# A change to a kernel

A Trainium2 kernel in raw Bass. Each change is traced through the code before it is run; then its result is given, and at the end why.

## The inputs

From the reference program:

~~~python
D_MODEL = 1024
BATCH = 1
SEQ = 512
DEPTH = 2
DEC_BATCH = 8
DEC_SEQ = 4
PAST_LEN = 4096
PAGE_SIZE = 128
GDN_HEADS = 4
GDN_DK = 128
GDN_DV = 128
GLA_HEADS = 4
GLA_DK = 64
GLA_DV = 128
GLA_GATE_RANK = 16
GLA_GATE_NORMALIZER = 16.0
SSD_HEADS = 8
SSD_HEADDIM = 64
SSD_GROUPS = 2
SSD_DSTATE = 128
CONV_WIDTH = 4
CHUNK = 64
D_FF = 2816
N_BRANCHES = 3
NORM_EPS = 1e-6
GDN_QK = GDN_HEADS * GDN_DK
GDN_V = GDN_HEADS * GDN_DV
GDN_CONV_DIM = 2 * GDN_QK + GDN_V
GLA_QK = GLA_HEADS * GLA_DK
GLA_V = GLA_HEADS * GLA_DV
SSD_INNER = SSD_HEADS * SSD_HEADDIM
SSD_BC = SSD_GROUPS * SSD_DSTATE
SSD_CONV_DIM = SSD_INNER + 2 * SSD_BC
IN_SIZES = (GDN_CONV_DIM, GDN_V, GDN_HEADS, GDN_HEADS,
            GLA_QK, GLA_QK, GLA_V, GLA_V, GLA_GATE_RANK,
            SSD_INNER, SSD_CONV_DIM, SSD_HEADS,
            N_BRANCHES * D_MODEL)
D_IN = sum(IN_SIZES)
kernel_name = 'hybrid_gdn_gla_ssd_macaron_step'
~~~

The reference program's inputs, by name, type and shape:

~~~text
x_prompt: float32 [1, 512, 1024]
x_sample: float32 [8, 4, 1024]
state_gdn_conv: float32 [2, 8, 3, 1536]
state_gdn: float32 [2, 8, 4, 128, 128]
state_gla: float32 [2, 8, 4, 64, 128]
state_ssd_conv: float32 [2, 8, 3, 1024]
state_ssd: float32 [2, 8, 8, 64, 128]
ffn1_norm_pre: float32 [2, 1024]
ffn1_norm_post: float32 [2, 1024]
ffn1_w_gate: float32 [2, 1024, 2816]
ffn1_w_up: float32 [2, 1024, 2816]
ffn1_w_down: float32 [2, 2816, 1024]
mix_norm_pre: float32 [2, 1024]
mix_norm_post: float32 [2, 1024]
w_in: float32 [2, 1024, 8224]
b_merge: float32 [2, 3, 1024]
gdn_conv_w: float32 [2, 1536, 4]
gdn_A_log: float32 [2, 4]
gdn_dt_bias: float32 [2, 4]
gdn_norm: float32 [2, 128]
gla_gate_up: float32 [2, 16, 256]
gla_gate_bias: float32 [2, 256]
gla_norm: float32 [2, 128]
ssd_conv_w: float32 [2, 1024, 4]
ssd_conv_b: float32 [2, 1024]
ssd_A_log: float32 [2, 8]
ssd_dt_bias: float32 [2, 8]
ssd_D: float32 [2, 8]
ssd_norm: float32 [2, 512]
w_br_gdn: float32 [2, 512, 1024]
w_br_gla: float32 [2, 512, 1024]
w_br_ssd: float32 [2, 512, 1024]
w_out: float32 [2, 1024, 1024]
ffn2_norm_pre: float32 [2, 1024]
ffn2_norm_post: float32 [2, 1024]
ffn2_w_gate: float32 [2, 1024, 2816]
ffn2_w_up: float32 [2, 1024, 2816]
ffn2_w_down: float32 [2, 2816, 1024]
~~~

## The kernel

This version passes the check below. Parts that the changes do not touch are left out, as marked.

~~~python
from contextlib import ExitStack
import concourse.bass as bass
import numpy as np
from concourse import mybir
P = 128
D_MODEL, DEPTH, D_FF = 1024, 2, 2816
SEQ, DEC_BATCH, DEC_SEQ = 512, 8, 4
# ... lines 8 to 13 stand in the diff
C = 128
CHUNKS = SEQ // C
STEPS = CHUNKS + 1
HEADS = 4
SSD_HEADS = 8
GDN_SCALE, GLA_SCALE = 128 ** -0.5, 64 ** -0.5
GLA_NORMALIZER = 16.0
CONV = 4
LEVELS, SAMPLE_LEVELS = 7, 2
GQ, GK, GV, GZ = 0, 4, 8, 12
LQ, LK, LV, LG = 16, 18, 20, 24
SZ, SX, SB, SC = 28, 32, 36, 38
# ... lines 26 to 40 left out
UPS, DOWNS = 2 * KF, 3 * KD
FFN_BLOCKS = UPS + DOWNS
B_FFN1, B_PROJ = 0, FFN_BLOCKS
B_MERGE = B_PROJ + 4 + 40
B_OUT = B_MERGE + 6 * KD
B_FFN2 = B_OUT + KD
BLOCKS = B_FFN2 + FFN_BLOCKS
RAW, SPLIT = 4, 2
DOWN_K = (8, 8, 6)
# ... lines 50 to 52 left out
MULT, ADD, SUB, MIN, MAX = ALU.mult, ALU.add, ALU.subtract, ALU.min, ALU.max
# ... lines 54 to 60 left out
        self.layer, self.n, self.states, self.levels = layer, n, states, levels
# ... lines 62 to 77 left out
FIRST = 0
# ... lines 79 to 84 left out
def trunk(nc, io):
    ctx = ExitStack()
    with ctx:
        base = -(-nc.sbuf_base // 64) * 64
        def at(name, offset, shape, dt=F32):
            return nc.alloc_sbuf_tensor_at(name, shape, dt, offset=base + offset)
        def sem(name):
            return ctx.enter_context(nc.semaphore(name))
        TB = T * 4
# ... lines 94 to 100 left out
        RING = place[0]
        raw = put("raw", [P, RAW, KD, P])
        wh = put("wh", [P, SPLIT, KD, P], F32R)
        wl = put("wl", [P, SPLIT, KD, P], F32R)
        cst = put("cst", [P, NCONST])
        prm = put("prm", [P, NPRM])
        rstd = put("rstd", [P, T])
        RSTD_POST = place[0]
        rstd_post = put("rstd_post", [P, T])
        nega = put("nega", [P, 1])
        cw = put("cw", [P, 16])
        cb = put("cb", [P, 4])
        bm = put("bm", [P, 6])
        R = place[0]
        assert base + R + 68 * TB <= nc.sbuf_usable_end, (base + R + 68 * TB, nc.sbuf_usable_end)
        def row(name, r, shape, dt=F32, more=0):
# ... lines 117 to 122 stand in the diff
        sil, prod = row("sil", 60, [P, 2, T]), row("prod", 62, [P, 2, T])
        proj = row("proj", 16, [P, TILES, T])
        PADW = 3 + SEQ + DEC_BATCH * (3 + DEC_SEQ)
        CW = PADW - 3
        pad = row("pad", 60, [P, 4, PADW])
        cacc = row("cacc", 57, [P, 2, PADW])
        cs_in = row("cs_in", 65, [P, CONV_TILES, DEC_BATCH, 3])
        cs_p = row("cs_p", 66, [P, CONV_TILES, 3])
        cs_s = row("cs_s", 66, [P, CONV_TILES, DEC_BATCH, 3], more=256)
        assert 4 * 4 * PADW <= 5 * TB and 2 * 4 * PADW <= 3 * TB
        sp, se, sl = (row(s, 16 + SX + i, [P, T]) for i, s in enumerate(("sp", "se", "sl")))
        cm = at("cm", RSTD_POST, [P, T])
# ... lines 135 to 145 left out
        gla_sample = dict(
            {n: at(f"t_{n}", RING + 17408 + 1024 * i, [P, 256]) for i, n in enumerate("gk a kt".split())},
            vt=at("t_vt", RING + 26624, [P, 512]),
            **{n: at(f"t_{n}", RING + 28672 + 256 * i, [P, 2 * SAMPLE]) for i, n in enumerate("bt eb er qs qe kd ks".split())},
            dl=at("t_dl", RING + 30464, [P, SAMPLE_LEVELS, 2 * SAMPLE]),
            att=at("t_att", RING + 30976, [P, HEADS * SAMPLE]),
            rc=at("t_rc", R + 58 * TB, [P, SAMPLE]), vc=at("t_vc", R + 58 * TB + 128, [P, 4 * SAMPLE]),
# ... lines 153 to 155 left out
        gla_prompt = dict(
            dl=at("l_dl", F0, [P, LEVELS, 256]),
# ... lines 158 to 160 left out
            rc=at("l_rc", R + 58 * TB, [P, P]))
# ... lines 162 to 172 left out
        nsq = row("nsq", 0, [P, 4, T])
        nrs = [row(f"nrs{i}", r, [P, 4, T]) for i, r in enumerate((12, 4, 20))]
        nt = [row(f"nt{i}", r, [P, 4, T]) for i, r in enumerate((8, 8, 16))]
        oh = [row(f"oh{i}", 16 + r, [P, 4, T], F32R) for i, r in enumerate((GV, LG, SX))]
        ol = [row(f"ol{i}", 16 + r, [P, 4, T], F32R) for i, r in enumerate((GZ, SB, SZ))]
        mh, ml = row("mh", 16 + GQ, [P, KD, T], F32R), row("ml", 16 + LQ, [P, KD, T], F32R)
        sg, mt_, mac = row("sg", 60, [P, 2, T]), row("mt", 62, [P, 1, T]), row("mac", 63, [P, 2, T])
        ps = ctx.enter_context(nc.psum_tensor("ps", [P, 8, 512], F32))
        ident, tri, rev = (cst[:, a:a + P] for a in (IDENT, TRI, REV))
        ones = cst[:, ONES:ONES + P]
        epsc = cst[:, EPSC:EPSC + 1]
        def pair(slot):
# ... lines 185 to 190 stand in the diff
        raw_full = [sem(f"raw_full{i}") for i in range(RAW)]
        hi_done, lo_done = sem("hi_done"), sem("lo_done")
        blk_done = sem("blk_done")
        sq_ready, sum_ready, ln_ready, rstd_ready = (sem(s) for s in ("sq_ready", "sum_ready", "ln_ready", "rstd_ready"))
        x_tmp, x_done = sem("x_tmp"), sem("x_done")
        hf_ready, hh_ready, hl_ready = sem("hf_ready"), sem("hh_ready"), sem("hl_ready")
# ... lines 197 to 212 stand in the diff
        st_in = [sem(f"st_in{b}") for b in range(3)]
        st_prompt, st_out = sem("st_prompt"), sem("st_out")
        n_ = {s: sem("o_" + s) for s in ("yz", "sq", "ss", "ln", "rs", "t", "tz", "hi", "lo")}
        sg_done, mac_tmp, mac_done, mh_done, ml_done, bm_ready = (
            sem(s) for s in ("sg_done", "mac_tmp", "mac_done", "mh_done", "ml_done", "bm_ready"))
        saved = sem("saved")
        def value(eng, v):
            eng.compute_val(v)
            eng.wait_ge(started, 1)
            return v
        def further(eng, v):
            eng.compute_val(v)
            eng.wait_ge(loaded, 32)
            return v
        block = ctx.enter_context(nc.Block())
        @block.sync
        def _(sp_):
            sp_.dma_start(cst[:], io["cst"]).then_inc(loaded, 16)
            sp_.dma_start(x[:], io["x"].rearrange("p (k t) -> p k t", k=KD)).then_inc(loaded, 16)
            def blocks(layer, first, i, nks, source):
                for j, nk in enumerate(nks):
                    sp_.wait_ge(lo_done, value(sp_, layer * BLOCKS + i * len(nks) + (first + j + 1)))
                    sp_.dma_start(raw[:, j % RAW, 0:nk, :], source(j)).then_inc(raw_full[j % RAW], 16)
            def tiles(name, index):
                return io[name][bass.ds(index, 1)].rearrange("a p (k m) -> p (a k) m", m=P)
            def ffn(layer, which, first):
# ... lines 239 to 241 left out
                k0 = np.cumsum((0,) + DOWN_K)
# ... lines 243 to 246 left out
            def save_prompt_states(layer):
                for name, cols, live in (("gdn", 512, gs), ("gla", 256, ls), ("ssd", 512, ss_)):
                    sp_.dma_start(io["out_p_" + name][bass.ds(layer, 1)].rearrange("a p n -> (a p) n"), live[:, 0:cols]).then_inc(st_prompt, 16)
# ... lines 250 to 272 left out
                       lambda j: tiles("narrow", layer)[:, 2 * j:2 * j + 2, :])
# ... lines 274 to 292 left out
        def _(pool):
            def blocks(layer, first, i, nks):
                for j, nk in enumerate(nks):
                    src = raw[:, j % RAW, 0:nk, :].rearrange("p k m -> p (k m)")
# ... lines 297 to 299 left out
                    pool.wait_ge(raw_full[j % RAW], value(pool, layer * (BLOCKS // RAW * 16) + i * (turns * 16) + 16 * ((first + j) // RAW + 1)))
                    pool.wait_ge(blk_done, further(pool, layer * BLOCKS + i * len(nks) + (first + j + 1)))
                    pool.tensor_scalar(hi, src, 1.0, 1.0, MULT, MULT).then_inc(hi_done, 1)
                    pool.wait_ge(hi_done, value(pool, layer * BLOCKS + i * len(nks) + (first + j + 1)))
                    pool.tensor_tensor(lo, src, hi.bitcast(F32), SUB).then_inc(lo_done, 1)
# ... lines 305 to 320 left out
        def _(pe):
            pe.wait_ge(loaded, 32)
            def products(j, slot, ks, moving, start, stop, ready=None):
                for n, k in enumerate(ks):
                    if ready:
                        ready(n)
                    mh_, ml_ = moving(n)
                    a, b = start and n == 0, stop and n == len(ks) - 1
                    halves_of = [(ps[:, 2 * slot + h, 0:HALF], slice(h * HALF, (h + 1) * HALF)) for h in range(2)]
                    for out, c in halves_of:
                        pe.matmul(out, wh[:, j % SPLIT, k, :], mh_[:, c], start=a, stop=False)
                    for out, c in halves_of:
                        pe.matmul(out, wh[:, j % SPLIT, k, :], ml_[:, c], start=False, stop=False)
                    for out, c in halves_of:
                        last = pe.matmul(out, wl[:, j % SPLIT, k, :], mh_[:, c], start=False, stop=b)
                return last
# ... lines 337 to 342 stand in the diff
                return ready
            def h_tiles(k):
                return hh[:, k, :], hl[:, k, :]
            def add_squares(src, start=False, stop=False):
                for h in range(2):
                    last = pe.matmul(ps[:, 6 + h, 0:HALF], ones, src[:, h * HALF:(h + 1) * HALF],
                                     start=start, stop=stop, skip_group_check=True)
                return last
            def eps_first():
                for h in range(2):
                    pe.matmul(ps[:, 6 + h, 0:HALF], ones, cst[:, EPSROW:EPSROW + 1].to_broadcast([P, HALF]),
                              start=True, stop=False, skip_group_check=True)
            def pre_stats(layer, stage):
                for k in range(KD):
                    pe.wait_ge(sq_ready, value(pe, layer * (6 * KD) + (stage * KD + k + 1)))
                    if k == 0:
# ... lines 359 to 374 stand in the diff
                            pe.wait_ge(sq_ready, value(pe, layer * (6 * KD) + i * 4 + (stage * KD + m)))
                            add_squares(sq[:, m - 1, :])
                    pe.wait_ge(sq_ready, value(pe, layer * (6 * KD) + i * 4 + (stage * KD + 4)))
                    add_squares(sq[:, 3, :], stop=True).then_inc(sum_ready, 1)
                turn(FIRST)
                with pe.Fori(1, 2) as i:
                    turn(i)
            def ffn(layer, which, first):
# ... lines 383 to 391 stand in the diff
                def ready(k):
                    if k in (0, KF - 2):
# ... lines 394 to 400 stand in the diff
                    cst[:, TRI_S:TRI_S + 32], cst[:, REV_S:REV_S + 32])
                pe.wait_ge(both["cc"], value(pe, step.once + 1))
                pe.transpose(ps[0:n, 2, 0:P], cc[:, 0:n], ident).then_inc(both["tmp"], 1)
                yield
                pe.wait_ge(both["tm"], value(pe, step.once + 1))
# ... lines 406 to 408 left out
                pe.wait_ge(g_["sq"], value(pe, step.once + 1))
# ... lines 410 to 419 left out
            def gdn(step):
# ... lines 421 to 429 left out
                pe.wait_ge(g_["qk"], value(pe, o + 1))
# ... lines 431 to 443 left out
                def through_state(bank, h, src):
                    c = slice(h * n, (h + 1) * n)
                    return pe.matmul(ps[:, bank, c], s_of(h, 0), src[:, c], start=(h == 0), stop=(bank == 3),
                                     skip_group_check=True)
# ... lines 448 to 545 left out
            def gla(step):
# ... lines 547 to 594 left out
                for h in range(HEADS):
                    r = slice(64 * (h % 2), 64 * (h % 2) + 64)
                    g = h // 2
                    for b in range(step.states):
                        s_b = ls[r, g * P:(g + 1) * P] if step.prompt else gla_states[r, b // 2, b % 2, g * P:(g + 1) * P]
                        pe.matmul(ps[:, 4 + h % 2, g * n + b * w_:g * n + (b + 1) * w_], s_b,
                                  L["qe"][r, g * n + b * w_:g * n + (b + 1) * w_], start=(b == 0), stop=False,
                                  skip_group_check=True)
# ... lines 603 to 627 left out
            def ssd(step):
# ... lines 629 to 657 left out
                for h in range(SSD_HEADS):
                    r = slice(64 * (h % 2), 64 * (h % 2) + 64)
                    t = h // 2
                    for b in range(step.states):
                        s_b = ss_[:, h * 64:(h + 1) * 64] if step.prompt else ssd_states[:, b, h * 64:(h + 1) * 64]
                        pe.matmul(ps[r, 6, t * n + b * w_:t * n + (b + 1) * w_], s_b,
                                  S["ce"][:, h * n + b * w_:h * n + (b + 1) * w_], start=(b == 0), stop=False,
                                  skip_group_check=True)
# ... lines 666 to 708 left out
            with pe.Fori(0, DEPTH) as layer:
                ffn(layer, 0, B_FFN1)
                pre_stats(layer, 2)
                for j in range(4):
                    product(layer, B_PROJ, 0, j, 4, 0, 2, lambda k: h_tiles(2 * j + k), j == 0, j == 3,
                            ready=lambda k: h_split(layer, 1)(2 * j + k))
# ... lines 715 to 727 left out
                pe.wait_ge(n_["ln"], value(pe, layer * 3 + 3))
                def merge(i):
                    for u in range(6):
                        pe.wait_ge(sg_done, value(pe, layer * 24 + i * 6 + (u + 1)))
                        product(layer, B_MERGE, i, 2 * u, 12, 2 * u % 4, 6, h_tiles, True, False,
                                ready=h_split(layer, 2) if i is FIRST and u == 0 else None)
                        pe.wait_ge(mac_done, value(pe, layer * 24 + i * 6 + (u + 1)))
                        pe.wait_ge(lo_done, value(pe, layer * BLOCKS + i * 12 + (B_MERGE + 2 * u + 2 + RAW)))
                        if i is FIRST and u == 0:
                            h_split(layer, 2)(KD - 1)
                        if i is FIRST and u < 2:
                            pe.wait_ge(n_["lo"], value(pe, layer * 3 + (u + 2)))
                        products(2 * u + 1, 2 * u % 4, (0, 1), lambda n: h_tiles(6 + n), False, True)
                        products(2 * u + 1, (2 * u + 1) % 4, range(2, 6), lambda k, u=u: (oh[u % 3][:, k, :], ol[u % 3][:, k, :]),
                                 True, True).then_inc(blk_done, 1)
                merge(FIRST)
                with pe.Fori(1, KD // 2) as i:
                    merge(i)
                def ready(k):
                    if k in (0, KD - 1):
# ... lines 748 to 754 stand in the diff
            act.wait_ge(loaded, 32)
            def rsqrt_stats(layer, stage, out):
                act.preload_act_table_set(LN_EXP)
                act.wait_ge(sum_ready, value(act, layer * SUMS[-1] + SUMS[stage]))
                act.activation(halves(out[:, :]), ps[:, 6:8, 0:HALF], ACT.Ln, scale=1.0 / D_MODEL).then_inc(ln_ready, 1)
                act.wait_ge(ln_ready, value(act, layer * 6 + (stage + 1)))
                act.activation(out[:, :], out[:, :], ACT.Exp, scale=-0.5).then_inc(rstd_ready, 1)
# ... lines 762 to 768 stand in the diff
                    act.activation(sq[:, k, :], x[:, k, :], ACT.Square).then_inc(sq_ready, 1)
                rsqrt_stats(layer, stage, rstd)
                split_h(layer, number)
# ... lines 772 to 792 stand in the diff
                return a[:, 0:k * n].rearrange("p (k t) -> p k t", k=k)
            def common(step):
                n, o = step.n, step.once
                act.wait_ge(g_["oc"], value(act, o + 1))
                act.activation(view(sq8, 8, n), proj[:, GQ:GQ + 8, step.cols], ACT.Square).then_inc(g_["sq"], 1)
                act.wait_ge(both["tmp"], value(act, o + 1))
                act.activation(tm[0:n, :], ps[0:n, 2, 0:P], ACT.Copy).then_inc(both["tm"], 1)
                yield
                act.wait_ge(both["cum"], value(act, o + 1))
                act.activation(br[:, 0:n], ps[:, 3, 2 * P:2 * P + n], ACT.Copy).then_inc(both["br"], 1)
                act.activation(gc[0:n, :], ps[0:n, 3, 0:P], ACT.Copy).then_inc(both["gc"], 1)
                act.activation(rg[0:n, ROW_A:ROW_A + 4], ps[0:n, 3, P + ROW_A:P + ROW_A + 4], ACT.Exp)
                act.activation(rg[0:n, ROW_DT:ROW_DT + 8], ps[0:n, 3, P + ROW_DT:P + ROW_DT + 8], ACT.Exp).then_inc(both["rg"], 1)
# ... lines 806 to 808 left out
                act.activation(rs8[:, 0:8 * n].rearrange("p (b c) -> p b c", c=w), ps[:, 0:8 * n // w, 0:w], ACT.Ln,
                               bias=epsc).then_inc(g_["ln"], 1)
                act.wait_ge(g_["ln"], value(act, o + 1))
                act.activation(rs8[:, 0:8 * n], rs8[:, 0:8 * n], ACT.Exp, scale=-0.5).then_inc(g_["rs"], 1)
                yield
            def gdn(step):
                n, o = step.n, step.once
                act.wait_ge(g_["bc"], value(act, o + 1))
                act.activation(eg[:, 0:4 * n], ps[:, 2, 0:4 * n], ACT.Exp).then_inc(g_["eg"], 1)
                yield
                act.wait_ge(g_["d"], value(act, o + 1))
                act.activation(dd[0:n, 0:4 * n], dd[0:n, 0:4 * n], ACT.Exp).then_inc(g_["dx"], 1)
                yield
                yield
                def turned():
                    act.wait_ge(g_["rtt"], value(act, o + 1))
                    act.activation(rr[0:n, :], ps[0:n, 3 if step.prompt else 2, :], ACT.Copy).then_inc(g_["r"], 1)
                act.wait_ge(g_["xtt"], value(act, o + 1))
                act.activation(xx[0:n, 0:4 * n], ps[0:n, 0, 0:4 * n], ACT.Copy).then_inc(g_["xi"], 1)
                yield
                for l in range(step.levels - 1):
                    act.wait_ge(g_["p"], value(act, step.solve + l + 1))
                    act.activation(pp[0:n, 0:4 * n], ps[0:n, 0, 0:4 * n], ACT.Copy).then_inc(g_["pc"], 1)
# ... lines 832 to 841 left out
                act.activation(uu[0:n, :], ps[0:n, 1, :], ACT.Copy).then_inc(g_["u"], 1)
# ... lines 843 to 847 left out
                act.activation(proj[:, GV:GV + 4, step.cols], view(out, 4, n), ACT.Copy).then_inc(g_["oc"], 1)
                yield
                if not step.prompt:
                    for h in range(HEADS):
                        yield
# ... lines 853 to 862 stand in the diff
                act.activation(L["eb"][:, 0:2 * n], ps[:, 5, 0:2 * n], ACT.Exp)
                act.activation(L["er"][:, 0:2 * n], ps[:, 5, 2 * n:4 * n], ACT.Exp).then_inc(l_["bt"], 1)
                yield
                act.wait_ge(l_["vtp"], value(act, o + 1))
                act.activation(L["vt"][0:n, :], ps[0:n, 4, :], ACT.Copy).then_inc(l_["vt"], 1)
                yield
                act.wait_ge(l_["kdp"], value(act, o + 1))
                act.activation(L["kt"][0:n, :], ps[0:n, 5, 0:256], ACT.Copy).then_inc(l_["kt"], 1)
                act.wait_ge(l_["dl"], value(act, o + 1))
                d = L["dl"][:, 0:step.levels, 0:2 * n]
                act.activation(d, d, ACT.Abs).then_inc(l_["d1"], 1)
                yield
                act.wait_ge(l_["d1"], value(act, o + 1))
                act.activation(d, d, ACT.Exp, scale=-1.0).then_inc(l_["d2"], 1)
# ... lines 877 to 884 left out
                last.then_inc(l_["oc"], 1)
# ... lines 886 to 888 left out
            def ssd(step):
# ... lines 890 to 893 left out
                act.activation(view(S["xbc"], 8, n), proj[:, SX:SX + 8, step.cols], ACT.Copy).then_inc(s_["st"], 1)
                act.wait_ge(s_["bc"], value(act, o + 1))
                act.activation(S["ea"][:, 0:8 * n].rearrange("p (b c) -> p b c", b=2), ps[:, 6:8, 0:4 * n], ACT.Exp).then_inc(s_["ea"], 1)
                yield
                act.wait_ge(s_["d"], value(act, o + 1))
                act.activation(S["dd"][0:n, 0:8 * n], S["dd"][0:n, 0:8 * n], ACT.Exp).then_inc(s_["dx"], 1)
# ... lines 900 to 904 left out
            def branch_norms(layer):
                def squares(number, b):
# ... lines 907 to 910 left out
                    src = proj[:, (GV, LV, SX)[b]:(GV, LV, SX)[b] + 4, :]
# ... lines 912 to 919 left out
                def exp(number, b):
# ... lines 921 to 923 left out
                def high(number, b):
                    act.wait_ge(n_["tz"], value(act, layer * 3 + (number + 1)))
                    act.activation(oh[b][:, :, :], nt[number][:, :, :], ACT.Copy).then_inc(n_["hi"], 1)
# ... lines 927 to 938 left out
            def project(layer):
# ... lines 940 to 943 left out
                def conv_group(i, first, tile, number):
                    def silu(j):
# ... lines 946 to 949 left out
                        act.activation(proj[:, t, SEQ:T].rearrange("p k (b s) -> p (k b) s", s=DEC_SEQ),
                                       by_batch(cacc[:, j % 2, 3 + SEQ:PADW])[:, :, 0:DEC_SEQ],
                                       ACT.Silu, bias=cb[:, j:j + 1]).then_inc(csil_done, 1)
                    for j in range(4):
# ... lines 954 to 960 left out
                        act.activation(s[:, :, 3:], b[:, SEQ - HALF:HALF].rearrange("p (b s) -> p b s", s=DEC_SEQ),
                                       ACT.Copy).then_inc(evict_done, 1)
# ... lines 963 to 965 left out
                def direct_group(i, first, tile, func):
                    for j in range(4):
                        block_in(i, first, j)
                        act.activation(proj[:, bass.ds(i * 4 + (tile + j), 1), :].rearrange("p k (a t) -> p (k a) t", a=2),
                                       pair(j), func).then_inc(evict_done, 1)
                act.wait_ge(blk_done, value(act, layer * BLOCKS + (B_PROJ + 4 + SPLIT)))
                act.activation(halves(proj[:, SMALL, :]), pair(0), ACT.Copy).then_inc(small_done, 1)
                act.wait_ge(cs_loaded, value(act, layer * 16 + 16))
                act.wait_ge(pad_zero, further(act, layer + 1))
                with act.Fori(0, 3) as i:
                    conv_group(i, 0, GQ, 0)
                with act.Fori(0, 2) as i:
                    direct_group(i, 3, LQ, ACT.Copy)
                narrow_columns(layer)
                with act.Fori(0, 2) as i:
                    conv_group(i, 5, SX, 12)
                for group, tile in ((7, GZ), (8, LG), (9, SZ)):
                    direct_group(0, group, tile, ACT.Silu)
# ... lines 984 to 994 stand in the diff
                ffn(layer, 0, B_FFN1)
                act.wait_ge(prm_in, value(act, layer * 16 + 16))
                pre_norm(layer, 2, 1)
                act.wait_ge(hl_ready, value(act, layer * (4 * KD) + 2 * KD))
                act.dma_start(cs_in[:, :, :, :].rearrange("p t b c -> p (t b c)"),
                              io["in_conv"][bass.ds(layer, 1)].rearrange("a p n -> (a p) n")).then_inc(cs_loaded, 16)
                project(layer)
                act.preload_act_table_set(LN_EXP)
                with act.Fori(0, CHUNKS) as c:
# ... lines 1004 to 1008 left out
                with act.Fori(0, KD // 2) as i:
                    for u in range(6):
                        if u == 0:
                            act.wait_ge(bm_ready, value(act, layer * 4 + i + 1))
                        act.wait_ge(blk_done, further(act, layer * BLOCKS + i * 12 + (B_MERGE + 2 * u + 2 + SPLIT)))
                        act.wait_ge(mac_done, further(act, layer * 24 + i * 6 + (u + 1)))
                        act.activation(halves(sg[:, u % 2, :]), pair(2 * u % 4), ACT.Sigmoid,
                                       bias=bm[:, u % 3 * 2 + u // 3:u % 3 * 2 + u // 3 + 1]).then_inc(sg_done, 1)
                        if u % 3 == 2:
                            act.wait_ge(mac_done, value(act, layer * 24 + i * 6 + (u + 3)))
                            act.activation(mh[:, bass.ds(i * 2 + u // 3, 1), :].rearrange("p k t -> p (k t)"),
                                           mac[:, u // 3, :], ACT.Copy).then_inc(mh_done, 1)
                reduce_out(layer, 3, B_OUT, 1)
# ... lines 1022 to 1041 stand in the diff
                    if k:
                        low(layer, number, k - 1)
                low(layer, number, KD - 1)
            def pre_norm(layer, stage, number, wcol):
                dve.wait_ge(rstd_ready, value(dve, layer * 6 + (stage + 1)))
                dve.wait_ge(x_done, further(dve, layer * (3 * KD) + (stage // 2 * KD + 1)))
                split_in(layer, number, wcol)
            def post_norm(layer, stage, wcol, scale):
                q = stage // 2
                dve.wait_ge(rstd_ready, value(dve, layer * 6 + (stage + 1)))
# ... lines 1052 to 1054 left out
                for k in range(KD):
                    dve.wait_ge(x_tmp, value(dve, layer * (3 * KD) + (q * KD + k + 1)))
                    dve.scalar_tensor_tensor(out=x[:, k, :], in0=f[:, k, :], scalar=scale, in1=x[:, k, :],
                                             op0=MULT, op1=ADD).then_inc(x_done, 1)
            def ffn(layer, which, first, wpre, wpost):
                pre_norm(layer, 4 * which, 3 * which, wpre)
# ... lines 1061 to 1074 stand in the diff
                    c0 = layer * CONV_TILES + i * 4 + number
                    dve.wait_ge(csil_done, value(dve, c0 + 2))
                    dve.tensor_copy(cw[:, :], prm[:, bass.ds(i * 16 + (CONVW + 4 * number), 16)])
                    dve.tensor_copy(cb[:, :], prm[:, bass.ds(i * 4 + (CONVB + number), 4)]).then_inc(cw_ready, 1)
                    dve.wait_ge(cw_ready, value(dve, layer * 5 + i + (number // 4 + 1)))
                    for j in range(4):
                        dve.wait_ge(evict_done, value(dve, layer * 40 + i * 4 + (4 * first + j + 5)))
# ... lines 1082 to 1097 left out
                with dve.Fori(0, 3) as i:
                    conv_group(i, 0, 0)
                narrow_columns(layer)
                with dve.Fori(0, 2) as i:
                    conv_group(i, 5, 12)
            def narrow_columns(layer):
                dve.wait_ge(small_done, value(dve, layer + 1))
                dve.wait_ge(narrow["alog"], further(dve, layer + 1))
# ... lines 1106 to 1112 stand in the diff
                dve.wait_ge(narrow["sp"], value(dve, layer * 2 + 2))
                dve.tensor_copy(cm[96:128, :], sp[64:96, :]).then_inc(narrow["dt"], 1)
                dve.wait_ge(narrow["beta"], value(dve, layer + 1))
                dve.wait_ge(narrow["dt"], further(dve, layer + 1))
            def view(a, k):
                return a.rearrange("p (k t) -> p k t", k=k)
# ... lines 1119 to 1126 left out
            def common(step):
                n, o = step.n, step.once
                dve.wait_ge(g_["oc"], value(dve, o + 1))
# ... lines 1130 to 1140 left out
            def gdn(step):
# ... lines 1142 to 1145 left out
                dve.scalar_tensor_tensor(out=view(qn[:, 0:w], 4), in0=proj[:, GQ:GQ + 4, step.cols], scalar=GDN_SCALE,
                                         in1=view(rs8[:, 0:w], 4), op0=MULT, op1=MULT).then_inc(g_["qk"], 1)
                dve.wait_ge(g_["bc"], value(dve, o + 1))
                dve.wait_ge(g_["eg"], further(dve, o + 1))
                dve.wait_ge(g_["qk"], further(dve, o + 1))
# ... lines 1151 to 1165 left out
                dve.tensor_tensor(att[0:n, 0:w], ps[0:n, 1, 0:w], dd[0:n, 0:w], MULT).then_inc(g_["at"], 1)
# ... lines 1167 to 1211 left out
                else:
# ... lines 1213 to 1219 left out
                    def add(h):
                        dve.wait_ge(g_["su"], value(dve, step.update + h + 1))
                        dve.wait_ge(g_["sm"], further(dve, step.layer * HEADS + h + 1))
# ... lines 1223 to 1226 left out
                    for h in range(HEADS):
# ... lines 1228 to 1232 left out
                        dve.tensor_tensor(s, s, each(eg[:, h * n + 3:(h + 1) * n:4], P), MULT).then_inc(g_["sm"], 1)
# ... lines 1234 to 1236 left out
            def gla(step):
# ... lines 1238 to 1240 left out
                dve.wait_ge(l_["oc"], value(dve, o + 1))
                dve.wait_ge(l_["s"], further(dve, o + 1))
                if not step.prompt:
                    dve.wait_ge(s_["s"], further(dve, o + 1))
                dve.tensor_copy(L["rc"][96:128, 0:n], proj[96:128, SMALL, step.cols]).then_inc(l_["rc"], 1)
                dve.tensor_copy(view(L["vc"][:, 0:4 * n], 4), proj[:, LV:LV + 4, step.cols]).then_inc(l_["vc"], 1)
                dve.memset(L["att"][0:n, 0:4 * n], 0.0)
                dve.wait_ge(l_["z"], value(dve, o + 1))
                dve.tensor_tensor(L["z"][0:n, :], ps[0:n, 4, 0:256], prm[0:n, GLAB:GLAB + 256], ADD).then_inc(l_["zt"], 1)
# ... lines 1250 to 1256 stand in the diff
                dve.tensor_scalar(L["gk"][0:n, :], L["gk"][0:n, :], 1.0 / GLA_NORMALIZER, None, MULT).then_inc(l_["gk"], 1)
                yield
                dve.wait_ge(l_["bt"], value(dve, o + 1))
                dve.wait_ge(l_["qk"], further(dve, o + 1))
                dve.tensor_tensor(L["qe"][:, 0:w], L["qs"][:, 0:w], L["eb"][:, 0:w], MULT)
                dve.tensor_tensor(L["kd"][:, 0:w], L["ks"][:, 0:w], L["er"][:, 0:w], MULT).then_inc(l_["qe"], 1)
# ... lines 1263 to 1268 left out
                    last = dve.tensor_tensor(by_block(L["dl"][:, l, 0:w], m), b,
                                             b[:, :, m:m + 1].to_broadcast([P, w // (2 * m), 2 * m]), SUB)
                last.then_inc(l_["dl"], 1)
                yield
                dve.wait_ge(l_["d2"], value(dve, o + 1))
# ... lines 1274 to 1278 left out
                last.then_inc(l_["ml"], 1)
                yield
                for l in range(step.levels + 1):
                    dve.wait_ge(l_["at"], value(dve, step.score + l + 1))
                    if l:
                        dve.wait_ge(l_["cp"], further(dve, step.score + l))
# ... lines 1285 to 1288 left out
                    last.then_inc(l_["cp"], 1)
# ... lines 1290 to 1292 left out
                if step.prompt:
                    dve.wait_ge(l_["su"], value(dve, step.update + 1))
# ... lines 1295 to 1315 left out
                        dve.tensor_tensor(vexp[0:n, :, :], over(L["vt"][0:n, h * P:(h + 1) * P], 8),
                                          each(cst[0:n, BMASK:BMASK + 8], P), MULT).then_inc(l_["ve"], 1)
                        s = heads_states(h)
                        decay = L["eb"][r, g * n + 3:(g + 1) * n:4].rearrange("p (t e o) -> p t e o", e=2, o=1)
                        dve.tensor_tensor(s, s, decay.to_broadcast([64, 4, 2, P]), MULT).then_inc(l_["sm"], 1)
# ... lines 1321 to 1415 left out
            with dve.Fori(0, DEPTH) as layer:
# ... lines 1417 to 1434 left out
                with dve.Fori(0, KD // 2) as i:
# ... lines 1436 to 1439 left out
                    for u in range(6):
# ... lines 1441 to 1444 left out
                        dst = mac[:, k, :] if r == 0 else mt_[:, 0, :]
# ... lines 1446 to 1485 left out
    out["narrow"] = tiles(small)
# ... lines 1487 to 1567 left out
~~~

## The check

Each version is built for the chip and then run in the instruction-level simulator with its race detector on. The run must end, and the outputs must be finite and agree with the reference within bounds. A version can fail by a data race, a semaphore race, a deadlock, NaN or inf, wrong values, a read of memory that it has not written, or a refusal by the build. The simulator fills memory that was never written with NaN and refuses most reads of bytes that still belong to an earlier tile.

## Change 1, to the kernel above

~~~diff
--- before.py
+++ after.py
@@ -8,6 +8,9 @@
 SAMPLE = DEC_BATCH * DEC_SEQ
 T = SEQ + SAMPLE
 HALF = T // 2
+NEAR = 90
+FAR = HALF - NEAR
+WIDE = HALF + NEAR
 KD = D_MODEL // P
 KF = D_FF // P
 EPS = 1e-6
@@ -117,6 +120,7 @@
             return at(name, R + r * TB + more, shape, dt)
         hh, hl = row("hh", 0, [P, KD, T], F32R), row("hl", 8, [P, KD, T], F32R)
         ah, al = row("ah", 16, [P, KF, T], F32R), row("al", 38, [P, KF, T], F32R)
+        hx, ax = row("hx", 0, [P, KD, 2 * T], F32R), row("ax", 16, [P, KF, 2 * T], F32R)
         f = row("f", 60, [P, KD, T])
         hf = row("hf", 60, [P, KD, T])
         sq = row("sq", 0, [P, KD, T])
@@ -185,6 +189,22 @@
             return ps[:, 2 * slot:2 * slot + 2, 0:HALF]
         def halves(ap):
             return ap.rearrange("p (a t) -> p a t", a=2)
+        def high_of(flat):
+            return flat[:, 0:2 * WIDE].rearrange("p (a t) -> p a t", a=2)[:, :, NEAR:WIDE]
+        def near_of(flat):
+            return flat[:, 0:2 * WIDE].rearrange("p (a t) -> p a t", a=2)[:, :, 0:NEAR]
+        def far_of(flat):
+            return flat[:, 2 * WIDE:2 * T].rearrange("p (a t) -> p a t", a=2)
+        def join(eng, slot, dst):
+            flat = ps[:, :, :].rearrange("p b c -> p (b c)")
+            near = ps[:, 3 * slot:3 * slot + 2, 0:2 * NEAR].rearrange("p a (e t) -> p a t e", e=2)
+            eng.reduce_sum(dst[:, :, 0:NEAR], near, axis=mybir.AxisListType.X)
+            for h in range(2):
+                a = (3 * slot + h) * 512 + 2 * NEAR
+                apart = (3 * slot + 2) * 512 + h * FAR - a
+                both_ = flat[:, a:a + 2 * apart].rearrange("p (e t) -> p t e", e=2)[:, 0:FAR, :]
+                last = eng.reduce_sum(dst[:, h, NEAR:HALF], both_, axis=mybir.AxisListType.X)
+            return last
         started = sem("started")
         loaded = sem("loaded")
         prm_in = sem("prm_in")
@@ -197,16 +217,17 @@
         sil_done, prod_done = sem("sil_done"), sem("prod_done")
         ah_done, al_done = sem("ah_done"), sem("al_done")
         out_done = sem("out_done")
+        gate_whole, up_whole = sem("gate_whole"), sem("up_whole")
         evict_done, small_done = sem("evict_done"), sem("small_done")
         pad_zero, tap, conv_done, csil_done = (sem(s) for s in ("pad_zero", "tap", "conv_done", "csil_done"))
         cs_loaded, cs_saved, cw_ready = sem("cs_loaded"), sem("cs_saved"), sem("cw_ready")
-        narrow = {s: sem("n_" + s) for s in ("alog", "z", "abs", "exp", "ln", "sp", "beta", "dt")}
+        narrow = {s: sem("n_" + s) for s in ("alog", "z", "ln", "sp", "beta", "dt")}
         both = {s: sem("r_" + s) for s in "cc tmp tm cum gc rg br".split()}
         g_ = {s: sem("g_" + s) for s in (
             "xx qx xtt bc d dx brb sq ss ln rs qk kk kt eg kg at atb xi kd al p pc q x "
             "tb sk rt rtt r up u o oc su sm s ue").split()}
         l_ = {s: sem("l_" + s) for s in (
-            "rc z zt a1 a2 a3 g1 gk b bt qk qe dl d1 d2 ml at cp vc vtp vt kdp kt o oc ve su sm s").split()}
+            "rc z zt a g1 gk b bt qk qe dl d1 d2 ml at cp vc vtp vt kdp kt o oc ve su sm s").split()}
         s_ = {s: sem("s_" + s) for s in (
             "bc d dx sa st tr ea ce att xd xe bt y yc xe2 su sm s").split()}
         zeroed = sem("zeroed")
@@ -337,6 +358,28 @@
             def product(layer, first, i, j, per, slot, nk, moving, start=True, stop=True, ready=None):
                 pe.wait_ge(lo_done, value(pe, layer * BLOCKS + i * per + (first + j + 1 + RAW)))
                 products(j, slot, range(nk), moving, start, stop, ready).then_inc(blk_done, 1)
+            def wide_product(layer, first, i, j, per, slot, nk, moving, start=True, stop=True, ready=None):
+                pe.wait_ge(lo_done, value(pe, layer * BLOCKS + i * per + (first + j + 1 + RAW)))
+                for k in range(nk):
+                    if ready:
+                        ready(k)
+                    flat, w = moving(k), wh[:, j % SPLIT, k, :]
+                    a, b = start and k == 0, stop and k == nk - 1
+                    def high():
+                        for h in range(2):
+                            pe.matmul(ps[:, 3 * slot + h, 0:WIDE], w, flat[:, h * WIDE:(h + 1) * WIDE], start=a, stop=b,
+                                      skip_group_check=True)
+                        return pe.matmul(ps[:, 3 * slot + 2, 0:2 * FAR], w, flat[:, 2 * WIDE:2 * T], start=a, stop=b,
+                                         skip_group_check=True)
+                    def low():
+                        for h in range(2):
+                            last = pe.matmul(ps[:, 3 * slot + h, NEAR:WIDE], wl[:, j % SPLIT, k, :],
+                                             flat[:, h * WIDE + NEAR:(h + 1) * WIDE], start=False, stop=False,
+                                             skip_group_check=True)
+                        return last
+                    for part in (high, low) if a else (low, high):
+                        last = part()
+                last.then_inc(blk_done, 1)
             def h_split(layer, number):
                 def ready(k):
                     pe.wait_ge(hl_ready, value(pe, layer * (4 * KD) + (number * KD + k + 1)))
@@ -359,16 +402,16 @@
                         eps_first()
                     last = add_squares(sq[:, k, :], stop=(k == KD - 1))
                 last.then_inc(sum_ready, 1)
-            def reduce_out(layer, stage, first, nks, moving, ready):
+            def reduce_out(layer, stage, first, nks, moving, ready, multiply):
                 per = len(nks)
                 k0 = np.cumsum((0,) + tuple(nks))
                 def turn(i):
                     for m in range(4):
                         pe.wait_ge(out_done, value(pe, layer * (3 * KD) + i * 4 + (stage // 2 * KD + m + 1)))
                         for b, nk in enumerate(nks):
-                            product(layer, first, i, per * m + b, 4 * per, m % 2, nk,
-                                    lambda k, b=b: moving(k0[b] + k), b == 0, b == per - 1,
-                                    ready=(lambda k, b=b: ready(k0[b] + k)) if i is FIRST and m == 0 else None)
+                            multiply(layer, first, i, per * m + b, 4 * per, m % 2, nk,
+                                     lambda k, b=b: moving(k0[b] + k), b == 0, b == per - 1,
+                                     ready=(lambda k, b=b: ready(k0[b] + k)) if i is FIRST and m == 0 else None)
                         if i is FIRST and m == 0:
                             eps_first()
                         if m:
@@ -383,9 +426,9 @@
                 pre_stats(layer, 4 * which)
                 def up(i):
                     for j in range(4):
-                        pe.wait_ge(prod_done if j % 2 else sil_done, value(pe, layer * (2 * KF) + i * 2 + (which * KF + j // 2 + 1)))
-                        product(layer, first, i, j, 4, j, KD, h_tiles,
-                                ready=h_split(layer, 3 * which) if i is FIRST and j == 0 else None)
+                        pe.wait_ge(up_whole if j % 2 else gate_whole, value(pe, layer * (2 * KF) + i * 2 + (which * KF + j // 2 + 2)))
+                        wide_product(layer, first, i, j, 4, j % 2, KD, lambda k: hx[:, k, :],
+                                     ready=h_split(layer, 3 * which) if i is FIRST and j == 0 else None)
                 up(FIRST)
                 with pe.Fori(1, KF // 2) as i:
                     up(i)
@@ -394,7 +437,7 @@
                         pe.wait_ge(al_done, value(pe, layer * (2 * KF) + (which * KF + KF - (0 if k else 2))))
                     if k == 0:
                         pe.wait_ge(sil_done, further(pe, layer * (2 * KF) + (which * KF + KF - 1 + 2)))
-                reduce_out(layer, 4 * which + 1, first + UPS, DOWN_K, lambda k: (ah[:, k, :], al[:, k, :]), ready)
+                reduce_out(layer, 4 * which + 1, first + UPS, DOWN_K, lambda k: ax[:, k, :], ready, wide_product)
             def common(step):
                 n = step.n
                 tri_n, rev_n = (tri, rev) if step.prompt else (
@@ -748,7 +791,7 @@
                         pe.wait_ge(ml_done, value(pe, layer * KD + (KD if k else KD - 1)))
                     if k == 0:
                         pe.wait_ge(sg_done, further(pe, layer * 24 + 25))
-                reduce_out(layer, 3, B_OUT, (KD,), lambda k: (mh[:, k, :], ml[:, k, :]), ready)
+                reduce_out(layer, 3, B_OUT, (KD,), lambda k: (mh[:, k, :], ml[:, k, :]), ready, product)
                 ffn(layer, 1, B_FFN2)
         @block.scalar
         def _(act):
@@ -762,7 +805,8 @@
             def split_h(layer, number):
                 for k in range(KD):
                     act.wait_ge(hf_ready, value(act, layer * (4 * KD) + (number * KD + k + 1)))
-                    act.activation(hh[:, k, :], hf[:, k, :], ACT.Copy).then_inc(hh_ready, 1)
+                    act.activation(high_of(hx[:, k, :]) if number in (0, 3) else halves(hh[:, k, :]), halves(hf[:, k, :]),
+                                   ACT.Copy).then_inc(hh_ready, 1)
             def pre_norm(layer, stage, number):
                 for k in range(KD):
                     act.wait_ge(x_done, value(act, layer * (3 * KD) + ((stage // 2 - 1) * KD + k + 2 if stage else 1)))
@@ -772,21 +816,24 @@
             def reduce_out(layer, stage, first, per):
                 with act.Fori(0, 2) as i:
                     for m in range(4):
-                        act.wait_ge(blk_done, value(act, layer * BLOCKS + i * (4 * per) + (first + per * m + per + SPLIT)))
-                        act.activation(sq[:, m, :].rearrange("p (a t) -> p a t", a=2), pair(m % 2), ACT.Square).then_inc(sq_ready, 1)
-                        act.activation(f[:, bass.ds(i * 4 + m, 1), :].rearrange("p k (a t) -> p (k a) t", a=2),
-                                       pair(m % 2), ACT.Copy).then_inc(out_done, 1)
+                        if stage == 3:
+                            act.wait_ge(blk_done, value(act, layer * BLOCKS + i * (4 * per) + (first + per * m + per + SPLIT)))
+                        else:
+                            act.wait_ge(out_done, value(act, layer * (3 * KD) + i * 4 + (stage // 2 * KD + m + 1 + SPLIT)))
+                        whole = f[:, bass.ds(i * 4 + m, 1), :].rearrange("p k (a t) -> p (k a) t", a=2)
+                        act.activation(halves(sq[:, m, :]), pair(m % 2) if stage == 3 else whole, ACT.Square).then_inc(sq_ready, 1)
+                        if stage == 3:
+                            act.activation(whole, pair(m % 2), ACT.Copy).then_inc(out_done, 1)
                 rsqrt_stats(layer, stage, rstd_post)
             def ffn(layer, which, first):
                 pre_norm(layer, 4 * which, 3 * which)
                 with act.Fori(0, KF // 2) as i:
                     for j in range(2):
                         n = layer * (2 * KF) + i * 2 + (which * KF + j)
-                        act.wait_ge(blk_done, value(act, layer * BLOCKS + i * 4 + (first + 2 * j + 1 + SPLIT)))
-                        act.wait_ge(prod_done, further(act, n + 1))
-                        act.activation(halves(sil[:, j, :]), pair(2 * j), ACT.Silu).then_inc(sil_done, 1)
+                        act.wait_ge(gate_whole, value(act, n + 1 + 2))
+                        act.activation(sil[:, j, :], sil[:, j, :], ACT.Silu).then_inc(sil_done, 1)
                         act.wait_ge(prod_done, value(act, n + 3))
-                        act.activation(ah[:, bass.ds(i * 2 + j, 1), :].rearrange("p k t -> p (k t)"), prod[:, j, :],
+                        act.activation(high_of(ax[:, bass.ds(i * 2 + j, 1), :].rearrange("p k t -> p (k t)")), halves(prod[:, j, :]),
                                        ACT.Copy).then_inc(ah_done, 1)
                 reduce_out(layer, 4 * which + 1, first + UPS, 3)
             def view(a, k, n):
@@ -853,10 +900,11 @@
             def gla(step):
                 n, o = step.n, step.once
                 L = gla_prompt if step.prompt else gla_sample
-                for a, (want, done, func, scale, bias) in enumerate((
-                        ("zt", "a1", ACT.Abs, 1.0, 0.0), ("a1", "a2", ACT.Exp, -1.0, 0.0), ("a2", "a3", ACT.Ln, 1.0, 1.0))):
-                    act.wait_ge(l_[want], value(act, o + 1))
-                    act.activation(L["a"][0:n, :], L["z" if a == 0 else "a"][0:n, :], func, scale=scale, bias=bias).then_inc(l_[done], 1)
+                act.wait_ge(l_["zt"], value(act, o + 1))
+                for a, (func, scale, bias) in enumerate(((ACT.Abs, 1.0, 0.0), (ACT.Exp, -1.0, 0.0), (ACT.Ln, 1.0, 1.0))):
+                    if a:
+                        act.wait_ge(l_["a"], value(act, step.layer * (3 * STEPS) + 3 * step.c + a))
+                    act.activation(L["a"][0:n, :], L["a" if a else "z"][0:n, :], func, scale=scale, bias=bias).then_inc(l_["a"], 1)
                 yield
                 act.wait_ge(l_["b"], value(act, o + 1))
                 act.activation(L["bt"][:, 0:2 * n], ps[:, 5, 0:2 * n], ACT.Copy)
@@ -984,11 +1032,12 @@
             def narrow_columns(layer):
                 act.preload_act_table_set(LN_EXP)
                 act.activation(nega[:, :], prm[:, ALOG:ALOG + 1], ACT.Exp).then_inc(narrow["alog"], 1)
-                for want, done, src, dst, func, scale, bias in (
-                        ("z", "abs", sp, se, ACT.Abs, 1.0, 0.0), ("abs", "exp", se, se, ACT.Exp, -1.0, 0.0),
-                        ("exp", "ln", se, sl, ACT.Ln, 1.0, 1.0)):
-                    act.wait_ge(narrow[want], value(act, layer + 1))
-                    act.activation(dst[:, :], src[:, :], func, scale=scale, bias=bias).then_inc(narrow[done], 1)
+                act.wait_ge(narrow["z"], value(act, layer + 1))
+                for a, (src, dst, func, scale, bias) in enumerate(((sp, se, ACT.Abs, 1.0, 0.0), (se, se, ACT.Exp, -1.0, 0.0),
+                                                                   (se, sl, ACT.Ln, 1.0, 1.0))):
+                    if a:
+                        act.wait_ge(narrow["ln"], value(act, layer * 3 + a))
+                    act.activation(dst[:, :], src[:, :], func, scale=scale, bias=bias).then_inc(narrow["ln"], 1)
                 act.wait_ge(narrow["sp"], value(act, layer * 2 + 2))
                 act.activation(cm[32:64, :], sp[32:64, :], ACT.Exp, scale=-1.0).then_inc(narrow["beta"], 1)
             with act.Fori(0, DEPTH) as layer:
@@ -1022,20 +1071,28 @@
                 ffn(layer, 1, B_FFN2)
         @block.vector
         def _(dve):
-            for n, (s, free) in enumerate(((blk_done, SPLIT), (sil_done, 2), (prod_done, 2), (out_done, 2),
+            for n, (s, free) in enumerate(((blk_done, SPLIT), (sil_done, 2), (prod_done, 2), (gate_whole, 2), (out_done, 2),
                                            (evict_done, 4), (csil_done, 2), (sg_done, 2), (mac_done, 2),
                                            (lo_done, RAW), (x_done, 1), (g_["s"], 1), (l_["s"], 1),
                                            (s_["s"], 1), (g_["oc"], 1), (l_["oc"], 1))):
                 dve.memset(cw[:, n:n + 1], 0.0).then_inc(s, free)
             dve.memset(cb[:, 0:1], 0.0).then_inc(s_["yc"], 1)
+            dve.memset(cb[:, 2:3], 0.0).then_inc(up_whole, 2)
             dve.memset(cb[:, 1:2], 0.0).then_inc(started, 1)
             dve.wait_ge(loaded, 32)
             def scale(k, wcol):
                 return dve.scalar_tensor_tensor(out=hf[:, k, :], in0=x[:, k, :], scalar=prm[:, wcol + k:wcol + k + 1],
                                                 in1=rstd[:, :], op0=MULT, op1=MULT)
+            def low_part(flat, whole):
+                high = high_of(flat).bitcast(F32)
+                dve.tensor_tensor(near_of(flat), halves(whole)[:, :, 0:NEAR], high[:, :, 0:NEAR], SUB)
+                return dve.tensor_tensor(far_of(flat), halves(whole)[:, :, NEAR:HALF], high[:, :, NEAR:HALF], SUB)
             def low(layer, number, k):
                 dve.wait_ge(hh_ready, value(dve, layer * (4 * KD) + (number * KD + k + 1)))
-                dve.tensor_tensor(hl[:, k, :], hf[:, k, :], hh[:, k, :].bitcast(F32), SUB).then_inc(hl_ready, 1)
+                if number in (0, 3):
+                    low_part(hx[:, k, :], hf[:, k, :]).then_inc(hl_ready, 1)
+                else:
+                    dve.tensor_tensor(hl[:, k, :], hf[:, k, :], hh[:, k, :].bitcast(F32), SUB).then_inc(hl_ready, 1)
             def split_in(layer, number, wcol):
                 for k in range(KD):
                     scale(k, wcol).then_inc(hf_ready, 1)
@@ -1061,14 +1118,23 @@
                 with dve.Fori(0, KF // 2) as i:
                     for j in range(2):
                         n = layer * (2 * KF) + i * 2 + (which * KF + j)
+                        dve.wait_ge(blk_done, value(dve, layer * BLOCKS + i * 4 + (first + 2 * j + 1 + SPLIT)))
+                        dve.wait_ge(prod_done, further(dve, n + 1))
+                        join(dve, 0, halves(sil[:, j, :])).then_inc(gate_whole, 1)
                         dve.wait_ge(blk_done, value(dve, layer * BLOCKS + i * 4 + (first + 2 * j + 2 + SPLIT)))
+                        dve.wait_ge(prod_done, further(dve, n + 2))
+                        join(dve, 1, pair(3)).then_inc(up_whole, 1)
+                        dve.wait_ge(up_whole, value(dve, n + 1 + 2))
                         dve.wait_ge(sil_done, further(dve, n + 3))
-                        dve.tensor_tensor(halves(prod[:, j, :]), halves(sil[:, j, :]), pair(2 * j + 1), MULT).then_inc(prod_done, 1)
+                        dve.tensor_tensor(halves(prod[:, j, :]), halves(sil[:, j, :]), pair(3), MULT).then_inc(prod_done, 1)
                         dve.wait_ge(prod_done, value(dve, n + 3))
                         dve.wait_ge(ah_done, further(dve, n + 1))
                         m = bass.ds(i * 2 + j, 1)
-                        dve.tensor_tensor(al[:, m, :].rearrange("p k t -> p (k t)"), prod[:, j, :],
-                                          ah[:, m, :].rearrange("p k t -> p (k t)").bitcast(F32), SUB).then_inc(al_done, 1)
+                        low_part(ax[:, m, :].rearrange("p k t -> p (k t)"), prod[:, j, :]).then_inc(al_done, 1)
+                with dve.Fori(0, 2) as i:
+                    for m in range(4):
+                        dve.wait_ge(blk_done, value(dve, layer * BLOCKS + i * 12 + (first + UPS + 3 * m + 3 + SPLIT)))
+                        join(dve, m % 2, f[:, bass.ds(i * 4 + m, 1), :].rearrange("p k (a t) -> p (k a) t", a=2)).then_inc(out_done, 1)
                 post_norm(layer, 4 * which + 1, wpost, 0.5)
             def project(layer):
                 def conv_group(i, first, number):
@@ -1106,7 +1172,7 @@
                 dve.tensor_scalar(nega[:, :], nega[:, :], -1.0, None, MULT)
                 dve.tensor_scalar(sp[:, :], proj[:, SMALL, :], prm[:, SIGN:SIGN + 1], prm[:, SBIAS:SBIAS + 1],
                                   MULT, ADD).then_inc(narrow["z"], 1)
-                dve.wait_ge(narrow["ln"], value(dve, layer + 1))
+                dve.wait_ge(narrow["ln"], value(dve, layer * 3 + 3))
                 dve.scalar_tensor_tensor(out=sp[:, :], in0=sp[:, :], scalar=0.0, in1=sl[:, :], op0=MAX, op1=ADD).then_inc(narrow["sp"], 1)
                 dve.wait_ge(narrow["sp"], value(dve, layer * 2 + 1))
                 dve.tensor_scalar(cm[:, :], sp[:, :], nega[:, 0:1], None, MULT).then_inc(narrow["sp"], 1)
@@ -1250,7 +1316,7 @@
                 dve.tensor_scalar(view(L["qs"][:, 0:w], 2), proj[:, LQ:LQ + 2, step.cols], GLA_SCALE, None, MULT)
                 dve.tensor_copy(view(L["ks"][:, 0:w], 2), proj[:, LK:LK + 2, step.cols]).then_inc(l_["qk"], 1)
                 yield
-                dve.wait_ge(l_["a3"], value(dve, o + 1))
+                dve.wait_ge(l_["a"], value(dve, step.layer * (3 * STEPS) + 3 * step.c + 3))
                 dve.wait_ge(l_["zt"], further(dve, o + 1))
                 dve.scalar_tensor_tensor(out=L["gk"][0:n, :], in0=L["z"][0:n, :], scalar=0.0, in1=L["a"][0:n, :], op0=MIN, op1=SUB).then_inc(l_["g1"], 1)
                 dve.wait_ge(l_["g1"], value(dve, o + 1))
~~~

### Trace

1. Diff in order.
   - Constants NEAR=90, FAR=182, WIDE=362 (HALF=272, T=544).
   - `hx` and `ax` are added over the `hh/hl` and `ah/al` rows.
   - Helpers `high_of`, `near_of`, `far_of` and `join` are added; `join` is a VectorE reduce over three PSUM banks.
   - Semaphores: `gate_whole` and `up_whole` are added; `abs`, `exp`, `a1`, `a2`, `a3` become counted `ln` and `a`.
   - PE: `wide_product` uses banks 3*slot to 3*slot+2; `reduce_out` takes `multiply`; `up` waits on the new semaphores and uses slots `j % 2`; down uses `ax`.
   - ACT: split into `hx`, in-place Silu on `sil`, squares from `f`, chains for `a` and `ln`.
   - DVE: initial increments, `low_part`, gate and up joins, `pair(3)` as destination (banks 6, 7), down joins into `f`.

2. Layout. `hx[:, k, :]` has 1088 elements: per half, 90 near lows then 272 highs (362), followed by 2*182 far lows from 724. 724+364=1088. `high_of` takes columns 90:362, `near_of` 0:90, `far_of` reshapes 724:1088 into two runs of 182. Every element read by the matmuls is written by ACT or by `low_part`. `hx` needs 16 rows from 0, exactly `hh` plus `hl`; `ax` needs 44 from 16, ending at 60.

3. `wide_product`. Slot 0 is banks 0,1,2 and slot 1 is banks 3,4,5. Columns are 362, 362 and 364, each within 512. At k=0 the high part starts each bank once with `start=a`, then the low part accumulates on 90:362 with start False. No second start falls into a bank of an open group, so the per-bank clearing described in the Trainium skill's "PSUM — Partial Sum Buffer" does no harm. For k>0 the high part is last and carries `stop=b`.

4. `join` arithmetic. Near sums columns t and 90+t. Far for slot 1, h=0: a=1716, apart=2560-1716=844, end 3404. For h=1: a=2228, apart=514, end 3256. Both are below 4096, and 182 fits within apart. The second element lands at bank 5 column h*182+t, the far low. The input is one PSUM tensor and the output is fp32; VectorE may write this to banks 6 and 7.

5. Initial values. The tuple now has 16 entries, n=0..15, and `cw` is [P, 16]. `cb[:, 2:3]` lies in [P, 4]. `gate_whole` and `up_whole` start at 2. Semaphore count: two added, four removed.

6. Gate path. DVE join n waits `prod_done` ≥ n+1, so product n-2 has read that `sil` slot. ACT waits `gate_whole` ≥ n+3, which is this join. Product n waits `sil_done` ≥ n+3. The first `sil` write over the `hf` rows follows a `blk_done` that needs every `hl_ready`, each after its `hh_ready`. Ordered.

7. Banks 6 and 7. Up join n waits `prod_done` ≥ n+2, so product n-1 has finished reading `pair(3)`. The first such write follows `rstd_ready`, hence the Ln read. Could `eps_first()` overwrite the last `pair(3)` before it is read? It comes after all of m=0's blocks, where `ready(20)` waits `al_done` for all 22, and the last low follows the last product. That closes.

8. Slot reuse inside `up`. PE at i=0, j=0 needs `gate_whole` ≥ 2, already there. At j=2 it needs 3, so gate join 0 has finished with banks 0-2. At i=1, j=0 it needs 4, gate join 1. At i=10, j=2 (gate 21) it needs 20+1+2=23, gate join 20. At j=3 `up_whole` ≥ 23, up join 20. Right within the loop.

9. Hand-over from `up` to down, layer 0, which=0. Down m=0, b=0 is slot 0, so its first matmuls write banks 0, 1 and 2 with start=True. The last reader of those banks is `join(dve, 0, halves(sil[:, j, :]))` for gate 21. Which wait orders it? The waits before that matmul are:
   - `out_done` ≥ 0+0+1, already met by the initial 2.
   - `lo_done` for block 44. The Pool chain behind it waits `raw_full` and `blk_done`; for that block `blk_done` ≥ 45 with the initial 2 means blocks up to 42 are complete. Block 42 is gate 21's product, not its join.
   - `al_done` with k=0: ≥ KF-2=20, so lows 0..19 are done.
   - `sil_done` ≥ KF-1+2=23; less the initial 2 that is 21, so Silu 0..20 are done.

10. Do any of these imply gate join 21? DVE's queue runs up join 20, product 20, low 20, then gate join 21. `al_done`=20 stops at low 19, Silu 20 needs only gate join 20, and block 43's `up_whole` ≥ 23 needs only up join 20. None reaches gate join 21. The old threshold fitted the old slots: gate 20 used pair 0 (banks 0,1) and gate 21 used pair 2 (banks 4,5), so Silu 20 was the last reader of what down m=0 overwrote. With `j % 2` both gates use slot 0, and the unchanged `KF - 1 + 2` is one short. The next wait that covers it is `ready(20)`, in block b=2, after blocks b=0 and b=1 have already written banks 0-2.

11. Timing against order. Block 43 sits between block 42 and the down block, so join 21 will often finish first, but only by duration. TensorE and VectorE are separate queues, and the skill's PSUM page requires a semaphore guard per bank and quadrant. The write and the read touch the same bytes in banks 0-2. The same hand-over recurs for which=1 and in layer 1.

12. Remaining places.
   - Down m=1 on slot 1 follows `ready(20)`, so up join 21 is complete.
   - Down joins: PE for m needs `out_done` ≥ m+1, giving join m-2, the same slot. ACT's square waits `out_done` ≥ m+3, this join.
   - `sq[:, m, :]` in the second trip follows a `blk_done` after PE's earlier `add_squares`.
   - Narrow `ln` rises by 3 a layer; waits 3*layer+1, +2, +3 match.
   - `l_["a"]` uses `step.c`, whose definition is left out; the count is 3 per step and 3*STEPS per layer.

13. Weighing. Arithmetic, layout, bank starts and the other waits hold. The missing order is structural, present on every schedule as an unordered PSUM write and read at the first FFN's change from up to down. Values would probably still be right by timing, so the forecast is that the race detector reports TensorE's down-projection write to banks 0-2 against VectorE's last gate join.

Verdict before the run: it fails with a data race (chance of passing: 10 in 100).

### Result

The version failed with a data race.

~~~text
PsumBankConflict: PSUM bank conflict (core 0): PE WRITE(ps) and the earlier DVE READ(ps) both use PSUM bank 0, partitions 0-31, and nothing orders them: the earlier instruction is DVE instruction #234 and engine PE is only synchronized with DVE instructions through #229.
Prior Instruction I-9379 : DVE TensorReduce out=[dt.float32@sil_70_set+634:[[1088, 128], [1, 182]]] in=[dt.float32@ps_set+180:[[4096, 128], [1, 182], [844, 2]]] op=AluOpType.add axis=AxisListType.X 
Current Instruction I-2171 :  PE Matmult wait:S[sil_done]>=R[PE_tmp_2167] out=[dt.float32@ps_set:[[4096, 128], [1, 362]]] in=[dt.float32r@ax_66_set:[[23936, 128], [1, 362]], dt.float32r@wh_51_set:[[2048, 128], [1, 128]]] start_tensor_calc=True stop_tensor_calc=False tile_size=(128, 128) tile_position=(0, 0) 
~~~

## Trying a fix

Steps 9 and 10 found it. The read at `ps_set+180` with output `sil_70_set+634` (544 + 90) is gate join 21's h=0 far sum; PE's start matmul at `ps_set` waits for `sil_done` one short. `gate_whole` at KF + 2 counts that reader itself.

~~~diff
--- before.py
+++ after.py
@@ -437,5 +437,5 @@
                         pe.wait_ge(al_done, value(pe, layer * (2 * KF) + (which * KF + KF - (0 if k else 2))))
                     if k == 0:
-                        pe.wait_ge(sil_done, further(pe, layer * (2 * KF) + (which * KF + KF - 1 + 2)))
+                        pe.wait_ge(gate_whole, further(pe, layer * (2 * KF) + (which * KF + KF + 2)))
                 reduce_out(layer, 4 * which + 1, first + UPS, DOWN_K, lambda k: ax[:, k, :], ready, wide_product)
             def common(step):
~~~

The initial 2 plus 22 joins per FFN make the target exact for both FFNs and both layers. Join 21 needs only blocks up to 42 and product 19, so no cycle forms. The next FFN's increments follow this wait through PE's later blocks. Up join 21 is still covered by `al_done` at 22 before slot 1 is reused. The remaining risk is a hidden second fault, such as the `l_["a"]` counts, whose `step.c` is left out. Chance of passing: 85 in 100.

The patched version passed the check.

The run confirms that nothing PE overwrites at the hand-over is still unordered; the patched version was not run on a chip. The patch cures the fault: `gate_whole` at 24 counts the 22nd join itself. The forecast's "needs only blocks up to 42 and product 19" counts the join's waits alone; DVE's queue also puts it behind product 20 and low 20, and no cycle forms.

## Why change 1 failed

The deciding rule is the Trainium skill's page "PSUM — Partial Sum Buffer": guard PSUM with semaphores by bank and quadrant. Before the change, gate 21 used `pair(2)`, banks 4 and 5, so Silu 20 was the last gate reader of banks 0 and 1. A chip is exposed too: an overlap raises `PSUM_COLLISION` with wrong reads, and a late join reads overwritten sums. How often that timing occurs is not run.

The trace in hindsight. The forecast of the trace was right, and steps 9 and 10 decided it; both hold. The result settles the question of step 9 for bank 0. The recurrence for which=1 and layer 1 in step 11 is not shown by the message, but the lines are the same. The `l_["a"]` count in step 12 rested on the left-out definition of `step.c`; the patched version passed with the same count, which supports it. "Values would probably still be right by timing" in step 13 is a guess, not run.

To carry over. When a change remaps products to other PSUM slots or moves the reading of a bank to another engine, recount each hand-over wait into the next phase against the last reader of the bank now reused, including waits whose lines the change leaves alone.
